# A change to a kernel

A Trainium2 kernel in raw Bass. Each change is traced through the code before it is run; then its result is given, and at the end why.

## The inputs

From the reference program:

~~~python
D_MODEL = 1024
BATCH = 1
SEQ = 256
DEPTH = 1
N_MIXERS = 2
ATT_HEADS = 8
ATT_HEAD_DIM = D_MODEL // ATT_HEADS
MOBA_BLOCK = 256
MOBA_TOPK = 3
MOBA_QUERY_CHUNK = 32
MLSTM_HEADS = 8
MLSTM_DV = D_MODEL // MLSTM_HEADS
MLSTM_DQK = MLSTM_DV // 2
MLSTM_CHUNK = 64
GATE_SOFTCAP = 15.0
D_FF = 4 * D_MODEL
RMS_EPS = 1e-6
N_ATTN_LAYERS = (DEPTH + N_MIXERS - 1) // N_MIXERS
N_MLSTM_LAYERS = DEPTH // N_MIXERS
DEPTH_2 = 2
CHUNK = 64
Q_BLOCK = 128
HEAD_DIM = 64
CONV_WIDTH = D_MODEL // 2
LRU_WIDTH = D_MODEL // 2
CONV_GROUPS = CONV_WIDTH // HEAD_DIM
LRU_HEADS = LRU_WIDTH // HEAD_DIM
SHORT_CONV_K = 3
LRU_CONV_K = 4
RG_C = 8.0
SB_HEADS = D_MODEL // HEAD_DIM
D_FF_2 = ((8 * D_MODEL // 3 + 255) // 256) * 256
N_MOD = 6
EPS = 1e-6
_drawn_inputs = setup_inputs
def setup_inputs(seed=0):
    out = dict(first_inputs(seed))
    for name, value in second_inputs(seed + 1).items():
        if name != "x":
            out[name + "_2"] = value
    return out
def setup_inputs(seed=0):
    import zlib
    import numpy as np
    out = dict(_drawn_inputs(seed))
    spreads = {}
    factors = {'l0_ada_b_2': 2.716,
     'l0_mix_norm_2': 8.0,
     'l0_conv_b_b_2': 64.0,
     'l0_rg_a_w_2': 3.487,
     'l0_rg_a_b_2': 64.0,
     'l0_rg_x_b_2': 64.0,
     'l0_ffn_norm_2': 64.0,
     'l1_ada_b_2': 4.141,
     'l1_mix_norm_2': 64.0,
     'l1_q_norm_2': 64.0,
     'l1_k_norm_2': 64.0,
     'l1_ffn_norm_2': 64.0,
     'l1_w_qkv_2': 2.669,
     'l1_w_out_2': 2.672}
    for name, (base, spread) in spreads.items():
        noise = np.random.default_rng([zlib.crc32(name.encode()), seed]).standard_normal(out[name].shape)
        drawn = base * np.exp(spread * noise) if base else spread * noise
        out[name] = __import__('jax').numpy.asarray(drawn.astype(out[name].dtype))
    for name, factor in factors.items():
        out[name] = (out[name] * factor).astype(out[name].dtype)
    return out
~~~

## The kernel

This version passes the check below. Parts that the changes do not touch are left out, as marked.

~~~python
from contextlib import ExitStack
import concourse.bass as bass
from concourse import mybir
F32 = mybir.dt.float32
F32R = mybir.dt.float32r
ALU = mybir.AluOpType
ACT = mybir.ActivationFunctionType
AX = mybir.AxisListType
P = 128
TOK = 256
NT = TOK // P
D = 1024
KB = D // P
CH = 512
# ... lines 15 to 18 left out
EPS = 1e-6
# ... lines 20 to 23 left out
SB_DH = D // SB_HEADS
# ... lines 25 to 30 left out
NJ_MLP = F_MLP // CH
NJ_SG = F_SG // 256
SC = P + TOK
U_QKV1 = 0
U_WO1 = U_QKV1 + 12
U_MLP = U_WO1 + 4
U_WIN = U_MLP + 4 * NJ_MLP
# ... lines 38 to 43 left out
R_CONV_A, R_CONV_B, R_CONV_BIAS, R_RG_A, R_RG_X, R_LAMBDA, N_ROWS = 0, 3, 7, 8, 9, 10, 11
def steps(text):
    return [(s[0], int(s[1:])) for s in text.split()]
# ... lines 47 to 59 stand in the diff
ADA_ORDER = tuple(range(12)), (0, 1, 2, 3, 4, 5, 8, 9, 6, 7, 10, 11)
QKV_CHUNKS = (0, 2, 1, 3, 4, 5)
# ... lines 62 to 66 left out
def block_program(nc, a, out):
    ctx = ExitStack()
    with ctx:
        def sb(name, shape, dt=F32):
            return ctx.enter_context(nc.sbuf_tensor(name, shape, dt))
        def ps(name, shape):
            return ctx.enter_context(nc.psum_tensor(name, shape, F32))
        def sem(name):
            return ctx.enter_context(nc.semaphore(name))
# ... lines 76 to 82 left out
        xn = sb("xn", [P, NT, D])
# ... lines 84 to 87 left out
        gain = sb("gain", [P, 4, D])
# ... lines 89 to 91 left out
        ones = sb("ones", [P, P])
        neg_dist = sb("neg_dist", [P, SC])
        sb_mask = sb("sb_mask", [P, P])
        cols = sb("cols", [P, LB, 16])
        silu_c = sb("silu_c", [P, KB])
        rg_w = sb("rg_w", [P, 2, LB, P])
        lam = sb("lam", [P, 10, LB])
# ... lines 99 to 104 stand in the diff
        qk_ss = sb("qk_ss", [P, 16])
        qk_rstd = sb("qk_rstd", [P, 16])
        att_max = sb("att_max", [P, 4, 2])
        att_nmax = sb("att_nmax", [P, 4, 2])
# ... lines 109 to 127 left out
        stick_keep, stick_left, stick_new = (gain[:, n, 0:2 * SC] for n in range(3))
# ... lines 129 to 145 left out
        acc = ps("acc", [P, 4, CH])
        ub = ps("ub", [P, 2, CH])
        tp = ps("tp", [P, 2, CH])
        o_bank = [acc[:, b, :] for b in range(4)] + [ub[:, 0, :], ub[:, 1, :], tp[:, 0, :], tp[:, 1, :]]
        def acc_tile(t):
            return acc[:, 2 * t:2 * t + 2, :].rearrange("p b n -> p (b n)")
# ... lines 152 to 160 left out
        def out_pairs(n):
            b = slice(2 * n, 2 * n + 2)
            if n < 2:
# ... lines 164 to 188 stand in the diff
        lo_done = sem("lo_done")
        w_used = sem("w_used")
        half_done = sem("half_done")
        tile0_done = sem("tile0_done")
# ... lines 193 to 198 left out
        ada_out = sem("ada_out")
        ada_gain_done = sem("ada_gain_done")
        consts = sem("consts")
# ... lines 202 to 206 left out
        lam_exp = sem("lam_exp")
        lam_done = sem("lam_done")
# ... lines 209 to 214 stand in the diff
        xn_done = sem("xn_done")
# ... lines 216 to 218 left out
        x_ready = sem("x_ready")
# ... lines 220 to 240 left out
        z_ready = sem("z_ready")
# ... lines 242 to 247 stand in the diff
        so_ready = sem("so_ready")
# ... lines 249 to 257 left out
        post_scaled = sem("post_scaled")
# ... lines 259 to 287 left out
        gains = [a["norm_mix_pre"][0], a["norm_mix_post"][0], a["norm_ffn_pre"][0], a["norm_ffn_post"][0],
                 a["l0_mix_norm_2"], a["l0_ffn_norm_2"], a["l1_mix_norm_2"], a["l1_ffn_norm_2"]]
        H0 = {"mlp": 0, 0: NJ_MLP, 1: NJ_MLP + NJ_SG}
        C0 = {"qkv1": 0, "win": 4, "qkv2": 5}
        T0 = {"qkv1": 0, "win": 1, "qkv2": 2}
        SG_U = (U_SG0, U_SG1)
        S0 = {0: 0, 1: NJ_SG - 1}
        def parts_to(u, i=None, per=0):
            return plus(2 * u, i, 2 * per)
# ... lines 297 to 300 left out
        def _(sp):
# ... lines 302 to 327 left out
            def load_ada(slot, rb, cols_of, before=None, i=None, per=0):
# ... lines 329 to 332 left out
                sp.dma_start(ada_slot[slot].unsqueeze(1), src).then_inc(ada_loaded[slot], 16)
            def load_mix(n):
                if n >= 6:
                    sp.wait_ge(mix_used, n - 5)
                sp.dma_start(mix_slot[n % 6], ada_w[0][:, n // 2, n % 2 * D:(n % 2 + 1) * D]).then_inc(mix_loaded[n % 6], 16)
            def load_gain(n):
                sp.dma_start(gain[:, n % 4, :], gains[n].partition_broadcast(P)).then_inc(gain_loaded[n], 16)
# ... lines 340 to 347 stand in the diff
            proj_T_half(U_QKV1 + 3, qkv1, QKV_CHUNKS[1] * CH + HALF)
# ... lines 349 to 355 left out
            for dst, src in vectors:
                sp.dma_start(dst, src).then_inc(rows_loaded, 16)
            small = []
# ... lines 359 to 365 stand in the diff
                    small.append((rg_w[q, g, :, q], a[name].rearrange("(b e) i j -> e i b j", e=2)[e]))
            for c in range(2, 6):
                for h in range(2):
                    u, col = U_QKV1 + 2 * c + h, QKV_CHUNKS[c] * CH
# ... lines 370 to 440 left out
            for c in range(6):
# ... lines 442 to 448 stand in the diff
            sp.wait_ge(stored, 16 * len(parts))
        @block.gpsimd
        def _(pool):
            n_chain = [0]
            def chained(ins):
                n_chain[0] += 1
                ins.then_inc(pool_chain, 1)
                pool.wait_ge(pool_chain, n_chain[0])
# ... lines 457 to 461 left out
            n_rstd = [0]
            def row_rstd(tiles=(0, 1)):
                for t in tiles:
                    n_rstd[0] += 1
                    pool.wait_ge(sq_done, n_rstd[0])
# ... lines 467 to 480 stand in the diff
            chained(pool.affine_select(out=ident[:, :], in_=ident[:, :], compare_op=ALU.not_equal, fill=1.0,
# ... lines 482 to 488 stand in the diff
                              allow_small_or_imprecise_dtypes=True))
            chained(pool.memset(sb_mask[:, :], 0.0))
            pool.affine_select(out=sb_mask[:, :], in_=sb_mask[:, :], compare_op=ALU.is_ge, fill=NEG, base=-1,
                               pattern=[[-1, P]], channel_multiplier=1).then_inc(consts, 1)
            for lo, n, q0 in ((0, P, 0), (P, TOK, P)):
                part = neg_dist[:, lo:lo + n]
                pool.affine_select(out=part, in_=part, compare_op=ALU.is_ge, fill=NEG, base=q0,
                                   pattern=[[-1, n]], channel_multiplier=1).then_inc(consts, 1)
# ... lines 497 to 510 stand in the diff
            start_sums(1, 2)
            row_rstd()
            pool.wait_ge(ada_gain_done, 3)
            chained(pool.memset(stick_new, 0.0))
            for last in (P - 1, SC - 1, SC + P - 1):
                pool.memset(stick_new[:, last:last + 1], 1.0).then_inc(new_sticks, 1)
            row_rstd()
        @block.scalar
        def _(act):
            n_chain = [0]
            def chained(ins):
                n_chain[0] += 1
                ins.then_inc(act_chain, 1)
                act.wait_ge(act_chain, n_chain[0])
            def split_hi(u, i=None, per=0):
                if u >= U_END:
                    return
                for v in range(2 * u, 2 * u + (1 if u == 0 else 2)):
                    split_part(v, i, per)
            def split_part(v, i=None, per=0):
                act.wait_ge(w_loaded[v % SLOTS], plus(16 * (v // SLOTS + 1), i, 16 * 2 * per // SLOTS))
                if v >= SLOTS:
                    act.wait_ge(w_used, plus(v - SLOTS + 1, i, 2 * per))
                act.activation(w_hi[:, v % SLOTS, :], w_raw[:, v % SLOTS, :], ACT.Copy).then_inc(hi_done, 1)
# ... lines 535 to 542 stand in the diff
            n_norm = [0]
            def norm(u, layer=None, parts=(0, 0, 0, 0)):
                k = n_norm[0]
# ... lines 546 to 553 stand in the diff
                        act.wait_ge(x_ready, 2 * (k - 1) + t + 1)
# ... lines 555 to 594 stand in the diff
                    if layer and c == 10:
                        act.wait_ge(x_ready, 8)
                    act.wait_ge(ada_sum, 12 * layer + n + 1)
                    dst = mod[:, c * CH:(c + 1) * CH] if c < 10 else gate_ffn[:, (c - 10) * CH:(c - 9) * CH]
                    act.activation(dst, sum_bank(12 * layer + n), ACT.Copy).then_inc(ada_out, 1)
# ... lines 600 to 604 left out
            def copy_features(u, bank, dst, b):
                act.wait_ge(w_used, parts_to(u + 2))
                act.activation(dst[:, b:b + 3:2, :], bank.rearrange("p (b n) -> p b n", n=TOK), ACT.Copy).then_inc(cT_a, 1)
            def copy_T(dst, ct, b, scale=1.0):
                act.wait_ge(cT0, ct + 1)
                act.activation(dst[:, b:b + 2, :], chunk_banks(ct)[:, 0, :].rearrange("p (b n) -> p b n", n=TOK),
                               ACT.Copy, scale=scale).then_inc(cT_a, 1)
# ... lines 612 to 617 stand in the diff
                    split_hi(U_QKV1 + n)
                elif step == "X":
                    act.wait_ge(cols_T, 1)
                    act.activation(cols[:, :, 0:N_ROWS], ub[:, 0, 0:64].rearrange("p (b r) -> p b r", r=16)[:, :, 0:N_ROWS],
                                   ACT.Copy).then_inc(cols_done, 1)
# ... lines 623 to 628 stand in the diff
                elif step == "E" and n < 4:
                    copy_features(U_QKV1 + 2 * n, acc[:, 2 * (n % 2), :], qkT, 4 * QKV_CHUNKS[n])
# ... lines 631 to 634 left out
                elif step == "A":
                    act.wait_ge(s_max, n + 1)
                    r = n % 4
                    for t, lo, w in ((0, 0, P), (1, P, TOK)):
                        act.activation(prob[:, r, lo:lo + w], prob[:, r, lo:lo + w], ACT.Exp, scale=DH ** -0.5,
                                       bias=att_nmax[:, r, t:t + 1], accum_out=att_sum[:, r, t:t + 1]).then_inc(s_exp, 1)
                elif step == "W":
                    act.wait_ge(pT_ready, n + 1)
                    act.activation(probT[:, n, :], tp[:, n % 2, 0:SC], ACT.Copy).then_inc(pT_copied, 1)
# ... lines 644 to 651 stand in the diff
                act.wait_ge(w_used, parts_to(u + 2))
                act.activation(gtok, tp[:, :, :], ACT.Relu).then_inc(act_h, 1)
                split_hi(u + 3)
# ... lines 655 to 683 left out
            def win_norm(u):
                n_norm[0] += 1
                act.wait_ge(half_done, 1)
# ... lines 687 to 707 stand in the diff
            win_norm(U_WIN)
            for step, n in LRU_STEPS:
# ... lines 710 to 734 left out
                elif step == "J":
                    act.wait_ge(lru_p, 1)
                    for b in range(LB):
                        last = act.activation(conv_a[:, b, :], uT[:, 4 + b, :], ACT.Copy,
                                              scale=cols[:, b, R_CONV_A + 2:R_CONV_A + 3])
# ... lines 740 to 813 left out
            for step, n in STICK_STEPS:
# ... lines 815 to 822 left out
                elif step == "N":
                    act.wait_ge(qk_ss_done, n + 1)
                    chained(act.activation(qk_rstd[:, :], qk_ss[:, :], ACT.Ln, scale=1.0 / SB_DH, bias=eps[:, 0:1]))
                    act.activation(qk_rstd[:, :], qk_rstd[:, :], ACT.Exp, scale=-0.5).then_inc(qk_rstd_done, 1)
                    if n == 3:
# ... lines 828 to 839 stand in the diff
                    if n >= 2:
                        act.wait_ge(wT_ready, n - 1)
                    act.activation(stick_w[:, n % 2, :].rearrange("p (h n) -> p h n", h=2), z, ACT.Sigmoid,
                                   scale=SB_DH ** -0.5).then_inc(z_beta, 1)
# ... lines 844 to 853 left out
        def _(dve):
            n_chain = [0]
            def chained(ins):
                n_chain[0] += 1
                ins.then_inc(dve_chain, 1)
                dve.wait_ge(dve_chain, n_chain[0])
            def split_lo(u, i=None, per=0):
                if u >= U_END:
                    return
                for v in range(2 * u, 2 * u + 2):
                    split_part(v, i, per)
            def split_part(v, i=None, per=0):
                if v == 1:
                    dve.wait_ge(hi0_done, 1)
                else:
                    dve.wait_ge(hi_done, hi_count(v, i, per))
                n = v % SLOTS
                dve.tensor_tensor(w_lo[:, n, :], w_raw[:, n, :], w_hi[:, n, :].bitcast(F32),
                                  ALU.subtract).then_inc(lo_done, 1)
# ... lines 873 to 877 left out
            n_norm, n_rstd = [0], [0]
            def norm_scale(t, g):
                chained(dve.tensor_tensor(xn[:, t, :], x[:, t, :], g, ALU.mult))
            def norm_rows(t, g, shift):
                n_rstd[0] += 1
                dve.wait_ge(rstd_done, n_rstd[0])
                src, op, by = (x[:, t, :], ALU.mult, g) if shift is None else (xn[:, t, :], ALU.add, shift)
                for g in range(2):
                    c = slice(g * CH, (g + 1) * CH)
                    dve.scalar_tensor_tensor(xn[:, t, c], src[:, c], rstd[:, t:t + 1], by[:, c], ALU.mult,
                                             op).then_inc(xn_done, 1)
            def norm_lo(t, q):
                k = n_norm[0]
                n_norm[0] += t * q
# ... lines 892 to 956 stand in the diff
                dve.wait_ge(norm_scaled, 2)
                norm_rows(1, g, shift)
                split_part(2 * u + 2)
# ... lines 960 to 967 left out
            def add_gated(t, n=None):
                part = columns(n)
                return dve.tensor_tensor(x[:, t, part], x[:, t, part], xn[:, t, part], ALU.add)
            def gated(t, g, n=None):
# ... lines 972 to 982 stand in the diff
                dve.wait_ge(x_ready, 2 * n + 1)
                norm_scale(0, g)
                dve.wait_ge(w_used, parts_to(u_end))
                gate(1, g_mod)
                norm_rows(0, g, shift)
                add_gated(1).then_inc(x_ready, 1)
# ... lines 989 to 1038 left out
            def ada_gain(layer, c, out):
                dve.wait_ge(ada_out, out)
                g = 4 + 2 * layer + (c == 4)
                dve.wait_ge(gain_loaded[g], 16)
                part = mod[:, c * D:(c + 1) * D]
                dve.scalar_tensor_tensor(part, part, 1.0, gain[:, g % 4, :], ALU.add, ALU.mult).then_inc(ada_gain_done, 1)
# ... lines 1045 to 1050 left out
            def copy_features(u, bank, dst, b):
                dve.wait_ge(w_used, parts_to(u + 2))
                dve.tensor_copy(dst[:, b + 1:b + 4:2, :], bank.rearrange("p (b n) -> p b n", n=TOK)).then_inc(cT_v, 1)
            def copy_T(dst, ct, b, scale=1.0):
                dve.wait_ge(cT1, ct + 1)
                dve.tensor_scalar(dst[:, b + 2:b + 4, :], chunk_banks(ct)[:, 1, :].rearrange("p (b n) -> p b n", n=TOK),
                                  scale, None, ALU.mult).then_inc(cT_v, 1)
# ... lines 1058 to 1071 stand in the diff
                dve.wait_ge(lam_exp, 1)
                e, s, s2, q, m = (lam[:, n, :] for n in (1, 3, 4, 5, 6))
                chained(dve.tensor_scalar(lam[:, 2, :], e, 2.0, None, ALU.add))
# ... lines 1075 to 1125 left out
                    dve.wait_ge(o_hi, n + 1)
                    bank_lo(aT_lo[:, n, :], aT_hi[:, n, :], o_bank[n][:, 0:TOK]).then_inc(o_lo, 1)
# ... lines 1128 to 1134 stand in the diff
                    ada(ada_of(j, t), j // 2 + 1, 1 + t, plus(j, i, 2), before, i, 6, 1)
                else:
# ... lines 1137 to 1183 left out
            with dve.Fori(0, (NJ_MLP - 4) // 2) as i:
                for q in range(2):
# ... lines 1186 to 1194 stand in the diff
                for b in range(LB):
                    ins = dve.tensor_scalar(dst[:, b, :], src[:, b, :], cols[:, b, row + width - 1:row + width],
                                            cols[:, b, bias:bias + 1], ALU.mult, ALU.add)
                chained(ins)
            def conv_taps(dst, src, row, width):
                for s in range(1, width):
                    if s > 1:
                        chained(ins)
                    for b in range(LB):
                        w = cols[:, b, row + width - 1 - s:row + width - s]
                        ins = dve.scalar_tensor_tensor(dst[:, b, s:], src[:, b, :TOK - s], w, dst[:, b, s:],
# ... lines 1206 to 1317 left out
            def qk_norm(c):
# ... lines 1319 to 1321 left out
                if c >= 2:
                    dve.wait_ge(cT1, T0["qkv2"] + c - 1)
                dve.tensor_tensor(dst, src, qk_rstd[:, :].unsqueeze(2).broadcast_to([P, 16, SB_DH]),
                                  ALU.mult).then_inc(chunk_v, 1)
            def stick_mask(p):
# ... lines 1327 to 1338 stand in the diff
            for step, n in STICK_STEPS:
                if step == "L":
                    split_part(2 * U_QKV2 + n)
# ... lines 1342 to 1344 left out
                elif step == "E":
# ... lines 1346 to 1356 stand in the diff
                    bank, hi, lo = out_pairs(n)
# ... lines 1358 to 1361 left out
            dve.wait_ge(ada_out, 24)
            gated_out(5, U_END, gate_ffn)
        @block.tensor
        def _(pe):
# ... lines 1366 to 1421 left out
            def down(u, h, i=None, per=0, first=False, lo_count=0, final=False, operand=(hT_hi, hT_lo)):
                if final:
# ... lines 1424 to 1426 left out
                        down_block(2 * u + k, 2 * h + k, t, n, False, False, lo=False, operand=operand)
# ... lines 1428 to 1440 stand in the diff
                    for n in range(2):
                        for k in range(2):
                            hi(1, n, k)
                            last = lo(1, n, k)
                            if n == 1:
                                last.then_inc(w_used, 1)
# ... lines 1447 to 1449 left out
                for k in range(2):
# ... lines 1451 to 1461 left out
                    else:
                        for t in range(NT):
                            for n in range(2):
                                last = down_block(v, 2 * h + k, t, n, first and k == 0, False, operand=operand)
                    last.then_inc(w_used, 1)
            n_norm = [0]
# ... lines 1468 to 1474 stand in the diff
                                            ident[:, :])
# ... lines 1476 to 1589 left out
            def out_unit(u, order, n, operand=None, lo_count=0, parts=(0, 1)):
                c, h = order[n]
                project(u + n, h, lambda t: acc[:, 2 * t + c, :], first=order[0][1], operand=operand, tile0=n == 3,
                        lo_count=lo_count, parts=parts)
            def chunk_T(ct, before):
# ... lines 1595 to 1598 left out
                for g, done in enumerate((cT0, cT1)):
                    for b in range(2):
                        for t in range(NT):
                            last = pe.transpose(chunk_banks(ct)[:, g, b * TOK + t * P:b * TOK + (t + 1) * P],
# ... lines 1603 to 1608 stand in the diff
                return pe.matmul(ub[:, h % 2, P:SC], q[:, P:TOK], k[:, :], start=True, stop=True)
# ... lines 1610 to 1666 left out
            tp_banks = tp[:, 0, :], tp[:, 1, :]
# ... lines 1668 to 1670 left out
            def ada_sums(layer, n0, n1):
                for n in range(n0, n1):
                    c, m = ADA_ORDER[layer][n], 12 * layer + n
                    if m >= 8:
                        pe.wait_ge(ada_out, m - 1)
                    of = mod_next if layer and c < 4 else mod
                    pe.matmul(sum_bank(m), ones[:, :], of[:, c * CH:(c + 1) * CH], start=True,
# ... lines 1678 to 1686 stand in the diff
                if j == 1:
# ... lines 1688 to 1703 left out
            pe.wait_ge(hT_lo_done, NJ_MLP)
# ... lines 1705 to 1711 stand in the diff
                if step == "U" and 1 < n < 10:
                    c = n // 2
                    if n == 2:
                        pe.wait_ge(ada_out, 8)
                    if c == 2:
                        pe.wait_ge(cT_a, C0["win"] + 1)
# ... lines 1718 to 1723 left out
                elif step == "U" and n >= 10:
# ... lines 1725 to 1729 left out
                    out_unit(U_WOUT0, OUT_HI_FIRST, n - 10, (hT_hi, hT_lo) if n < 12 else None,
                             lo_count=y if n % 2 == 0 else 0)
# ... lines 1732 to 1853 left out
~~~

## The check

Each version is built for the chip and then run in the instruction-level simulator with its race detector on. The run must end, and the outputs must be finite and agree with the reference within bounds. A version can fail by a data race, a semaphore race, a deadlock, NaN or inf, wrong values, a read of memory that it has not written, or a refusal by the build. The simulator fills memory that was never written with NaN and refuses most reads of bytes that still belong to an earlier tile.

## Change 1, to the kernel above

~~~diff
--- before.py
+++ after.py
@@ -47,13 +47,13 @@
 ATT_STEPS = steps("""L1 U0 H2 L2 U1 H3 E0 L3 U2 H4 T0 L4 U3 H5 L5 E1 X0 G0 G1 U4 H6 L6 Y0 U5 H7 E2 S0 L7 G2 G3 G4 U6 H8 A0 S1 L8
     U7 H9 E3 L9 W0 A1 S2 U8 H10 W1 G5 L10 A2 S3 G6 U9 H11 E4 W2 L11 A3 S4 G7 U10 H12 W3 G8 L12 A4 S5 G9 G10
     U11 E5 A5 W4 S6 V0 V1 V2 V3 S7 W5 H13 L13 A6 A7 G11 G12 U12 W6 W7 V4 V5 V6 V7 H14 L14 G13 U13 H15 L15 G14
-    U14 H16 L16 G15 U15""")
-STICK_STEPS = steps("""H4 L4 H5 L5 Q0 R0 N0 H6 L6 H7 L7 P4 H8 L8 P5 T0 H9 L9 P6 H10 L10 P7 Q1 R1 N1 H11 L11 P8 H12 L12
-    P9 T1 H13 L13 P10 H14 L14 P11 Q2 R2 N2 H15 L15 P12 H16 L16 P13 T2 H17 L17 P14 H18 L18 P15 Q3 R3 N3 H19 L19
-    P16 S0 H20 M0 L20 G0 A0 P17 T3 S1 H21 M1 L21 G1 A1 P18 S2 W0 H22 M2 L22 G2 A2 C0 P19 S3 W1 H23 M3 L23 G3 A3 E4 C1
-    P20 S4 W2 H24 M4 L24 G4 A4 C2 P21 S5 W3 V0 V1 H25 M5 L25 G5 A5 C3 O0 P22 S6 W4 V2 V3 H26 M6 L26 G6 A6 C4 O1
-    P23 S7 W5 E5 H27 M7 L27 G7 A7 C5 P24 W6 H28 L28 C6 P25 W7 V4 V5 C7 O2 H29 L29 P26 V6 V7 O3 H30 L30
-    P27 H31 L31 P28 H32 P29 H33 P30""")
+    G15 U14 H16 L16 U15""")
+STICK_STEPS = steps("""H4 L4 H5 L5 Q0 R0 N0 H6 L6 H7 L7 P4 H8 L8 P5 T0 B0 H9 L9 P6 H10 L10 P7 Q1 R1 N1 H11 L11 P8 H12 L12
+    P9 T1 B1 H13 L13 P10 H14 L14 P11 Q2 R2 N2 H15 L15 P12 H16 L16 P13 T2 B2 H17 L17 P14 H18 L18 P15 Q3 R3 N3 H19
+    P16 S0 M0 L19 G0 H20 A0 P17 T3 S1 M1 H21 D0 L20 G1 A1 P18 W0 S2 M2 D1 B3 H22 C0 G2 L21 A2
+    P19 W1 S3 M3 D2 H23 C1 G3 L22 A3 P20 W2 S4 M4 D3 H24 C2 E4 G4 L23 A4 P21 W3 S5 V0 V1 M5 D4 H25 C3 G5 L24 A5 O0
+    P22 W4 S6 V2 V3 M6 D5 H26 C4 G6 L25 A6 O1 P23 W5 S7 E5 M7 D6 H27 C5 G7 L26 A7 D7 P24 W6 H28 L27 C6
+    P25 W7 L28 V4 V5 C7 O2 H29 L29 P26 V6 V7 O3 H30 L30 P27 H31 L31 P28 H32 P29 H33 P30""")
 LRU_STEPS = steps("""B6 U0 H2 L2 U1 H3 E0 L3 M6 U2 H4 T0 L4 C0 B7 U3 H5 E1 L5 U4 H6 G0 L6 U5 H7 G1 D0 E2 M7
     L7 U6 H8 L8 D1 U7 H9 L9 Q0 E3 P0 U8 H10 Y0 L10 R0 J0 U9 H11 E4 L11 K0 W0 U10 H12 Z0 L12 Z1
     U11 H13 L13 I0 W1 U12 H14 U13""")
@@ -99,6 +99,7 @@
         sums = sb("sums", [P, 2])
         half_sums = sb("half_sums", [P, 4])
         var = sb("var", [P, 2])
+        log_var = sb("log_var", [P, 2])
         rstd = sb("rstd", [P, 2])
         half = sb("half", [P, 1])
         eps = sb("eps", [P, 1])
@@ -164,25 +165,28 @@
                 return acc[:, n, :].rearrange("p (b n) -> p b n", n=TOK), hT_hi[:, b, :], hT_lo[:, b, :]
             return ub[:, n - 2, :].rearrange("p (b n) -> p b n", n=TOK), aT_hi[:, b, :], aT_lo[:, b, :]
         def sum_bank(m):
-            if 4 <= m < 8:
-                return (acc[:, 1, :], ub[:, 0, :], ub[:, 1, :], acc[:, 2, :])[m - 4]
-            return (tp if m in (0, 1, 8, 9, 10, 11) else ub)[:, m % 2, :]
+            if m < 8:
+                return (tp[:, 1, :] if m < 4 else acc[:, 1, :], ub[:, 0, :], ub[:, 1, :], acc[:, 2, :])[m % 4]
+            return (tp if m < 12 else ub)[:, m % 2, :]
         def ada_of(j, t):
             return 3 * (j % 2) + t
         def blocks_in(banks):
             return banks.rearrange("p a (b n) -> p a b n", n=TOK)
         def blocks_of(banks):
             return banks.rearrange("p a (b n) -> p b a n", n=TOK)
-        NORMS_T = 1, 3, 5
+        NORMS_T = 3, 5
         def norm_banks(k, t):
             if k in NORMS_T:
                 return [acc[:, 2 * t, :], acc[:, 2 * t + 1, :]]
+            if k == 1:
+                return [acc[:, 0, :], acc[:, 1, :]]
             if k == 2:
                 return [tp[:, 0, :], tp[:, 1, :]]
             return [ub[:, 0, :], ub[:, 1, :]] if t else [tp[:, 0, :], tp[:, 1, :]]
         x_loaded = [sem("x_loaded0"), sem("x_loaded1")]
         rows_loaded = sem("rows_loaded")
         small_loaded = sem("small_loaded")
+        gain_spread = sem("gain_spread")
         gain_loaded = [sem(f"gain_loaded{n}") for n in range(8)]
         w_loaded = [sem(f"w_loaded{n}") for n in range(SLOTS)]
         hi_done = sem("hi_done")
@@ -209,6 +213,7 @@
         hi0_done = sem("hi0_done")
         sq_done = sem("sq_done")
         sq_half = sem("sq_half")
+        var_done = sem("var_done")
         x_half = sem("x_half")
         norm_scaled = sem("norm_scaled")
         rstd_done = sem("rstd_done")
@@ -242,6 +247,7 @@
         z_masked = sem("z_masked")
         z_keep = sem("z_keep")
         z_beta = sem("z_beta")
+        z_left = sem("z_left")
         z_w = sem("z_w")
         wT_ready = sem("wT_ready")
         wT_copied = sem("wT_copied")
@@ -340,8 +346,8 @@
             def load_x(t):
                 sp.dma_start(x[:, t, :], a["x"][0, t * P:(t + 1) * P, :]).then_inc(x_loaded[t], 16)
             load_x(0)
-            load_gain(0)
             proj_half(U_QKV1, qkv1, 0, 0)
+            sp.wait_ge(x_loaded[0], 16)
             load_x(1)
             proj_half(U_QKV1 + 1, qkv1, 0, 1)
             proj_T_half(U_QKV1 + 2, qkv1, QKV_CHUNKS[1] * CH)
@@ -359,7 +365,7 @@
             for g, name in enumerate(("l1_q_norm_2", "l1_k_norm_2")):
                 for e in range(2):
                     small.append((qk_gain[SB_DH * e:SB_DH * (e + 1), g:g + 1], a[name].rearrange("(p a) -> p a", a=1)))
-            sp.wait_ge(consts, 1)
+            sp.wait_ge(consts, 2)
             for g, name in enumerate(("l0_rg_a_w_2", "l0_rg_x_w_2")):
                 for e in range(2):
                     q = slice(LRU_HEAD * e, LRU_HEAD * (e + 1))
@@ -442,7 +448,7 @@
                 proj(U_QKV2 + 2 * c, qkv2, QKV_CHUNKS[c] * CH)
             project_out(U_WOUT1, w_out1, OUT_LO_FIRST)
             swiglu(1)
-            parts = ((0, slice(0, D)), (1, slice(0, CH)), (1, slice(CH, D)))
+            parts = [(t, slice(c * CH, (c + 1) * CH)) for t in range(NT) for c in range(2)]
             for n, (t, c) in enumerate(parts):
                 sp.wait_ge(x_ready, 11 + n)
                 sp.dma_start(out[0, t * P:(t + 1) * P, c], x[:, t, c]).then_inc(stored, 16)
@@ -467,14 +473,12 @@
                     chained(pool.tensor_scalar(var[:, t:t + 1], sums[:, t:t + 1], 1.0 / D, EPS, ALU.mult, ALU.add))
                     pool.tensor_tensor(rstd[:, t:t + 1], var[:, t:t + 1], half[:, 0:1], ALU.pow).then_inc(rstd_done, 1)
             n_half = [0]
-            def half_rstd(t, a, b):
+            def half_var(t, h):
                 n_half[0] += 1
+                n_rstd[0] += 1
                 pool.wait_ge(sq_half, n_half[0])
-                chained(pool.tensor_scalar(var[:, t:t + 1], half_sums[:, a:a + 1], EPS, None, ALU.add))
-                n_rstd[0] += 1
-                pool.wait_ge(sq_done, n_rstd[0])
-                chained(pool.tensor_tensor(var[:, t:t + 1], half_sums[:, b:b + 1], var[:, t:t + 1], ALU.add))
-                pool.tensor_tensor(rstd[:, t:t + 1], var[:, t:t + 1], half[:, 0:1], ALU.pow).then_inc(rstd_done, 1)
+                pool.tensor_scalar(var[:, t:t + 1], half_sums[:, 2 * t + h:2 * t + h + 1], EPS, None,
+                                   ALU.add).then_inc(var_done, 1)
             chained(pool.memset(half[:, :], -0.5))
             pool.memset(eps[:, :], EPS)
             chained(pool.memset(ident[:, :], 0.0))
@@ -482,7 +486,6 @@
                                        base=0, pattern=[[-1, P]], channel_multiplier=1))
             pool.memset(rg_w[:, :, :, :], 0.0).then_inc(consts, 1)
             row_rstd()
-            pool.memset(ones[:, :], 1.0).then_inc(consts, 1)
             chained(pool.iota(neg_dist[:, 0:P], pattern=[[1, P]], base=0, channel_multiplier=-1,
                               allow_small_or_imprecise_dtypes=True))
             chained(pool.iota(neg_dist[:, P:SC], pattern=[[1, TOK]], base=-P, channel_multiplier=-1,
@@ -497,14 +500,17 @@
             for step, n in ATT_STEPS:
                 if step == "E" and n < 3:
                     start_sums(0, n)
-            row_rstd((0, 0, 1, 1))
+            half_var(0, 0)
+            half_var(1, 0)
+            half_var(0, 0)
+            half_var(1, 0)
             pool.wait_ge(o_ready, HEADS)
             pool.wait_ge(mix_used, 16)
             start_sums(1, 0, mod_next)
-            half_rstd(0, 0, 1)
-            half_rstd(0, 0, 1)
-            half_rstd(1, 3, 2)
-            half_rstd(1, 2, 3)
+            half_var(0, 0)
+            half_var(0, 0)
+            half_var(1, 1)
+            half_var(1, 0)
             row_rstd()
             pool.wait_ge(xn_done, 16)
             start_sums(1, 1)
@@ -535,8 +541,18 @@
             def splits(u0, u1):
                 for u in range(u0, u1):
                     split_hi(u)
+            n_sq, n_var = [0], [0]
             def row_square(t, src):
+                n_sq[0] += 1
                 act.activation(squares[:, t, :], src, ACT.Square, accum_out=sums[:, t:t + 1]).then_inc(sq_done, 1)
+            def half_rstd(t, h):
+                n_sq[0] += 1
+                n_var[0] += 1
+                act.wait_ge(sq_done, n_sq[0])
+                act.wait_ge(var_done, n_var[0])
+                chained(act.activation(log_var[:, t:t + 1], half_sums[:, 2 * t + h:2 * t + h + 1], ACT.Ln,
+                                       bias=var[:, t:t + 1]))
+                act.activation(rstd[:, t:t + 1], log_var[:, t:t + 1], ACT.Exp, scale=-0.5).then_inc(rstd_done, 1)
             def half_square(t, h, src, done):
                 act.activation(squares[:, t, h * CH:(h + 1) * CH], src, ACT.Square, scale=D ** -0.5,
                                accum_out=half_sums[:, 2 * t + h:2 * t + h + 1]).then_inc(done, 1)
@@ -546,8 +562,6 @@
                 n_norm[0] += 1
                 ada_parts(layer, parts[0], parts[1])
                 for t in range(NT):
-                    if k == 1 and t == 0:
-                        continue
                     if k == 0:
                         act.wait_ge(x_loaded[t], 16)
                     else:
@@ -555,40 +569,25 @@
                     row_square(t, x[:, t, :])
                     if k == 4:
                         split_part(2 * u + 2 + t)
-                    if t == 0 or k in (2, 4):
+                    if t == 0 or k == 4:
                         ada_parts(layer, parts[1 + t], parts[2 + t])
+                    if t == 0 and k == 0:
+                        split_hi(u)
                     if t == 0 and k in (0, 4):
-                        norm_hi(k, 0, u if k == 0 else None)
-                if k in (2, 3, 5):
+                        norm_hi(k, 0)
+                if k in (3, 5):
                     norm_hi(k, 0)
-                if k in (0, 2):
+                if k == 0:
                     split_hi(u + 1)
                 elif k in (3, 5):
                     split_hi(u + 1)
                     ada_parts(layer, parts[2], parts[3])
                 norm_hi(k, 1)
-            def norm_hi(k, t, u=None):
+            def norm_hi(k, t):
                 for g in range(2):
-                    if u is not None and g == 1:
-                        split_hi(u)
                     act.wait_ge(nT_done, 4 * k + 2 * t + g + 1)
                     act.activation(aT_hi[:, 4 * g:4 * g + 4, t * P:(t + 1) * P],
                                    norm_banks(k, t)[g].rearrange("p (b n) -> p b n", n=P), ACT.Copy).then_inc(n_hi, 1)
-            def post_norm(n, u_end):
-                act.wait_ge(tile0_done, n + 1)
-                row_square(0, acc_tile(0))
-                if n == 0:
-                    split_part(2 * u_end + 2)
-                    act.wait_ge(x_ready, 1)
-                    row_square(0, x[:, 0, :])
-                act.wait_ge(w_used, parts_to(u_end))
-                if n == 0:
-                    act.wait_ge(post_scaled, 1)
-                row_square(1, acc_tile(1))
-                if n == 0:
-                    ada_parts(0, 0, 2)
-                    split_part(2 * u_end + 3)
-                    norm_hi(1, 0)
             def ada_parts(layer, n0, n1):
                 for n in range(n0, n1):
                     c = ADA_ORDER[layer][n]
@@ -612,6 +611,7 @@
             def copy_v(u, n):
                 act.wait_ge(w_used, parts_to(u + 2))
                 act.activation(vtok[:, 0, n * CH:(n + 1) * CH], acc[:, 2 * n, :], ACT.Copy).then_inc(v_a, 1)
+            act.dma_start(gain[0:1, 0, :], gains[0].rearrange("(a n) -> a n", a=1)).then_inc(gain_loaded[0], 16)
             norm(U_QKV1)
             for step, n in ATT_STEPS:
                 if step == "H":
@@ -623,6 +623,7 @@
                     act.activation(silu_c[:, :], ub[:, 0, 64:64 + KB], ACT.Silu).then_inc(cols_done, 1)
                     act.wait_ge(cols_done, 1)
                     chained(act.activation(lam[:, 0, :], cols[:, :, R_LAMBDA], ACT.Abs))
+                    act.preload_act_table_set("natural_log_exp_and_others")
                     act.activation(lam[:, 1, :], lam[:, 0, :], ACT.Exp, scale=-1.0).then_inc(lam_exp, 1)
                 elif step == "E" and n == 0:
                     copy_chunk(U_QKV1, acc[:, 0, :], T0["qkv1"])
@@ -644,8 +645,33 @@
                 elif step == "V":
                     act.wait_ge(o_ready, n + 1)
                     act.activation(aT_hi[:, n, :], o_bank[n][:, 0:TOK], ACT.Copy).then_inc(o_hi, 1)
-            post_norm(0, U_MLP)
-            norm(U_MLP)
+            def mlp_norm(u):
+                n_norm[0] += 1
+                act.wait_ge(w_used, parts_to(u - 1))
+                half_square(0, 0, acc[:, 0, :], sq_half)
+                half_square(1, 0, acc[:, 2, :], sq_half)
+                act.wait_ge(tile0_done, 1)
+                half_square(0, 1, acc[:, 1, :], sq_done)
+                half_rstd(0, 1)
+                split_part(2 * u + 2)
+                act.wait_ge(x_half, 1)
+                half_square(0, 0, x[:, 0, 0:CH], sq_half)
+                act.wait_ge(x_ready, 1)
+                half_square(0, 1, x[:, 0, CH:D], sq_done)
+                half_rstd(0, 1)
+                act.wait_ge(post_scaled, 2)
+                half_square(1, 1, acc[:, 3, :], sq_done)
+                half_rstd(1, 1)
+                norm_hi(1, 0)
+                split_part(2 * u + 3)
+                act.wait_ge(x_half, 2)
+                half_square(1, 0, x[:, 1, 0:CH], sq_half)
+                act.wait_ge(x_ready, 2)
+                half_square(1, 1, x[:, 1, CH:D], sq_done)
+                half_rstd(1, 1)
+                ada_parts(0, 0, 2)
+                norm_hi(1, 1)
+            mlp_norm(U_MLP)
             def mlp_first(u):
                 ada_parts(0, 2, 4)
                 split_hi(u + 2)
@@ -687,21 +713,25 @@
                 half_square(0, 0, acc[:, 0, :], sq_half)
                 act.wait_ge(tile0_done, 2)
                 half_square(0, 1, acc[:, 1, :], sq_done)
-                act.wait_ge(x_half, 1)
+                half_rstd(0, 1)
+                act.wait_ge(x_half, 3)
                 half_square(0, 0, x[:, 0, 0:CH], sq_half)
                 act.wait_ge(x_ready, 3)
                 half_square(0, 1, x[:, 0, CH:D], sq_done)
+                half_rstd(0, 1)
                 split_part(2 * u + 2)
                 act.wait_ge(w_used, parts_to(u))
                 half_square(1, 1, acc[:, 3, :], sq_half)
-                act.wait_ge(post_scaled, 3)
+                act.wait_ge(post_scaled, 4)
                 half_square(1, 0, acc[:, 2, :], sq_done)
+                half_rstd(1, 0)
                 norm_hi(2, 0)
                 split_part(2 * u + 3)
-                act.wait_ge(x_half, 2)
+                act.wait_ge(x_half, 4)
                 half_square(1, 0, x[:, 1, 0:CH], sq_half)
                 act.wait_ge(x_ready, 4)
                 half_square(1, 1, x[:, 1, CH:D], sq_done)
+                half_rstd(1, 1)
                 ada_parts(0, 4, 6)
                 norm_hi(2, 1)
                 ada_parts(0, 6, 8)
@@ -828,12 +858,12 @@
                         act.preload_act_table_set("sigmoid_and_others")
                 elif step == "E":
                     copy_v(U_QKV2 + 2 * n, n - 4)
-                elif step == "T":
+                elif step == "B":
                     copy_T(qkT, T0["qkv2"] + n, 4 * QKV_CHUNKS[n], qk_gain[:, n % 2:n % 2 + 1])
                 elif step == "G":
                     act.wait_ge(z_masked, n + 1)
                     if n >= 1:
-                        act.wait_ge(z_w, n)
+                        act.wait_ge(z_left, n)
                     z = ub[:, :, 0:SC]
                     act.activation(stick_keep.rearrange("p (h n) -> p h n", h=2), z, ACT.Sigmoid,
                                    scale=-SB_DH ** -0.5).then_inc(z_keep, 1)
@@ -892,65 +922,67 @@
                 dve.wait_ge(n_hi, 4 * k + 2 * t + q + 1)
                 part = (slice(None), slice(4 * q, 4 * q + 4), slice(t * P, (t + 1) * P))
                 bank_lo(aT_lo[part], aT_hi[part], norm_banks(k, t)[q].rearrange("p (b n) -> p b n", n=P)).then_inc(n_lo, 1)
-            def post_norm_scale(t, g):
+            half = slice(0, CH), slice(CH, D)
+            def scaled(t, h, g):
+                c = half[h]
+                return dve.tensor_tensor(xn[:, t, c], acc[:, 2 * t + h, :], g[:, c], ALU.mult)
+            def added(t, h):
+                c = half[h]
+                return dve.scalar_tensor_tensor(x[:, t, c], xn[:, t, c], rstd[:, t:t + 1], x[:, t, c], ALU.mult, ALU.add)
+            def gained(t, h, g):
+                c = half[h]
+                return dve.tensor_tensor(xn[:, t, c], x[:, t, c], g[:, c], ALU.mult)
+            def mlp_norm(u, g_post, g):
+                dve.wait_ge(sq_half, 1)
+                scaled(0, 0, g_post)
                 dve.wait_ge(sq_done, n_rstd[0] + 1)
-                chained(dve.tensor_tensor(xn[:, t, :], acc_tile(t), g, ALU.mult))
-            def post_norm_add(t, n):
-                dve.wait_ge(rstd_done, n)
-                dve.scalar_tensor_tensor(x[:, t, :], xn[:, t, :], rstd[:, t:t + 1], x[:, t, :], ALU.mult,
-                                         ALU.add).then_inc(x_ready, 1)
-            def post_norm_plain(u_end, g_post, g):
-                dve.wait_ge(tile0_done, 1)
-                post_norm_scale(0, g_post)
+                scaled(0, 1, g_post).then_inc(post_scaled, 1)
                 n_rstd[0] += 1
-                post_norm_add(0, n_rstd[0])
-                dve.wait_ge(w_used, parts_to(u_end))
-                dve.tensor_tensor(xn[:, 1, :], acc_tile(1), g_post, ALU.mult).then_inc(post_scaled, 1)
+                dve.wait_ge(rstd_done, n_rstd[0])
+                dve.wait_ge(post_scaled, 1)
+                added(0, 0).then_inc(x_half, 1)
+                added(0, 1).then_inc(x_ready, 1)
+                dve.wait_ge(sq_half, 2)
+                scaled(1, 0, g_post)
+                dve.wait_ge(w_used, parts_to(u))
+                scaled(1, 1, g_post).then_inc(post_scaled, 1)
                 dve.wait_ge(x_ready, 1)
                 norm_rows(0, g, None)
                 n_rstd[0] += 1
-                dve.wait_ge(post_scaled, 1)
-                post_norm_add(1, n_rstd[0])
-                split_part(2 * u_end + 2)
+                dve.wait_ge(rstd_done, n_rstd[0])
+                dve.wait_ge(post_scaled, 2)
+                added(1, 0).then_inc(x_half, 1)
+                added(1, 1).then_inc(x_ready, 1)
                 norm_lo(0, 0)
                 norm_lo(0, 1)
+                split_part(2 * u + 2)
                 dve.wait_ge(x_ready, 2)
                 norm_rows(1, g, None)
-                split_part(2 * u_end + 3)
+                split_part(2 * u + 3)
                 norm_lo(1, 0)
                 norm_lo(1, 1)
             def win_norm(u, g_post, g, shift):
-                half = slice(0, CH), slice(CH, D)
-                def scaled(t, h):
-                    c = half[h]
-                    return dve.tensor_tensor(xn[:, t, c], acc[:, 2 * t + h, :], g_post[:, c], ALU.mult)
-                def added(t, h):
-                    c = half[h]
-                    return dve.scalar_tensor_tensor(x[:, t, c], xn[:, t, c], rstd[:, t:t + 1], x[:, t, c], ALU.mult, ALU.add)
-                def gained(t, h):
-                    c = half[h]
-                    return dve.tensor_tensor(xn[:, t, c], x[:, t, c], g[:, c], ALU.mult)
                 def residual(t):
                     n_rstd[0] += 1
                     dve.wait_ge(rstd_done, n_rstd[0])
-                    dve.wait_ge(post_scaled, 2 + 2 * t)
+                    dve.wait_ge(post_scaled, 3 + 2 * t)
                     added(t, 0).then_inc(x_half, 1)
                     added(t, 1).then_inc(x_ready, 1)
-                    dve.wait_ge(x_half, 1 + t)
-                    gained(t, 0)
+                    dve.wait_ge(x_half, 3 + t)
+                    gained(t, 0, g)
                     dve.wait_ge(x_ready, 3 + t)
-                    gained(t, 1).then_inc(norm_scaled, 1)
-                dve.wait_ge(sq_half, 1)
-                scaled(0, 0)
+                    gained(t, 1, g).then_inc(norm_scaled, 1)
+                dve.wait_ge(sq_half, 5)
+                scaled(0, 0, g_post)
                 dve.wait_ge(sq_done, n_rstd[0] + 1)
-                scaled(0, 1).then_inc(post_scaled, 1)
+                scaled(0, 1, g_post).then_inc(post_scaled, 1)
                 residual(0)
                 dve.wait_ge(half_done, 2)
-                scaled(1, 0).then_inc(post_scaled, 1)
+                scaled(1, 0, g_post).then_inc(post_scaled, 1)
                 dve.wait_ge(norm_scaled, 1)
                 norm_rows(0, g, shift)
-                dve.wait_ge(sq_half, 3)
-                scaled(1, 1).then_inc(post_scaled, 1)
+                dve.wait_ge(sq_half, 7)
+                scaled(1, 1, g_post).then_inc(post_scaled, 1)
                 norm_lo(0, 0)
                 residual(1)
                 norm_lo(0, 1)
@@ -972,11 +1004,14 @@
                 gate(t, g, n)
                 return add_gated(t, n)
             def gated_out(n, u_end, g_mod):
+                dve.wait_ge(half_done, n)
+                gated(0, g_mod, 0).then_inc(x_ready, 1)
                 dve.wait_ge(tile0_done, n + 1)
-                gated(0, g_mod).then_inc(x_ready, 1)
+                gated(0, g_mod, 1).then_inc(x_ready, 1)
+                dve.wait_ge(half_done, n + 1)
+                gated(1, g_mod, 0).then_inc(x_ready, 1)
                 dve.wait_ge(w_used, parts_to(u_end))
-                for c in range(2):
-                    gated(1, g_mod, c).then_inc(x_ready, 1)
+                gated(1, g_mod, 1).then_inc(x_ready, 1)
             def gated_norm(n, u_end, g_mod, g, shift):
                 dve.wait_ge(tile0_done, n + 1)
                 gated(0, g_mod).then_inc(x_ready, 1)
@@ -1058,14 +1093,18 @@
             def copy_v(u, n):
                 dve.wait_ge(w_used, parts_to(u + 2))
                 dve.tensor_copy(vtok[:, 1, n * CH:(n + 1) * CH], acc[:, 2 * n + 1, :]).then_inc(v_v, 1)
-            dve.wait_ge(gain_loaded[0], 16)
             for t in range(NT):
-                dve.wait_ge(x_loaded[t], 16)
-                norm_rows(t, gain[:, 0, :], None)
+                n_rstd[0] += 1
+                dve.wait_ge(rstd_done, n_rstd[0])
+                for c in range(2):
+                    dve.wait_ge(gain_spread, c + 1)
+                    dve.scalar_tensor_tensor(xn[:, t, c * CH:(c + 1) * CH], x[:, t, c * CH:(c + 1) * CH], rstd[:, t:t + 1],
+                                             acc[:, 2 + c, :], ALU.mult, ALU.mult).then_inc(xn_done, 1)
                 if t == 0:
+                    split_part(0)
                     dve.wait_ge(w_loaded[1], 16)
                     dve.tensor_copy(w_hi[:, 1, :], w_raw[:, 1, :]).then_inc(hi0_done, 1)
-                    split_lo(U_QKV1)
+                    split_part(1)
                 norm_lo(t, 0)
                 norm_lo(t, 1)
             def lambda_columns():
@@ -1128,7 +1167,7 @@
             dve.wait_ge(gain_loaded[1], 16)
             dve.wait_ge(gain_loaded[2], 16)
             dve.wait_ge(mix_used, 16)
-            post_norm_plain(U_MLP, gain[:, 1, :], gain[:, 2, :])
+            mlp_norm(U_MLP, gain[:, 1, :], gain[:, 2, :])
             def ada_third(j, t, i=None):
                 before = 3 * j - 2 + t if j > 1 else max(2 * j + t - 1, 0)
                 if t < 2:
@@ -1186,9 +1225,10 @@
                     mlp_slice(U_MLP + 6 + 4 * q, 2 + q, i)
             for j in range(NJ_MLP - 2, NJ_MLP):
                 mlp_slice(U_MLP + 4 * j - 2, j)
-            split_lo(U_WIN)
+            split_part(2 * U_WIN)
+            ada_gain(0, 1, 4)
+            split_part(2 * U_WIN + 1)
             dve.wait_ge(gain_loaded[3], 16)
-            ada_gain(0, 1, 4)
             dve.wait_ge(ada_gain_done, 1)
             win_norm(U_WIN, gain[:, 3, :], G_M, SH_M)
             def conv_last(dst, src, row, width, bias):
@@ -1327,12 +1367,17 @@
                 dve.wait_ge(z_ready, p + 1)
                 diag = ub[:, :, :].rearrange("p a (b n) -> p (a b) n", n=TOK)[:, :, 0:P]
                 dve.tensor_tensor(diag, diag, sb_mask[:, :].unsqueeze(1).broadcast_to([P, 4, P]), ALU.add).then_inc(z_masked, 1)
+            def stick_left_of(p):
+                n = 2 * SC - 1
+                if p >= 1:
+                    dve.wait_ge(z_w, p)
+                dve.wait_ge(z_keep, p + 1)
+                dve.tensor_tensor_scan(stick_left[:, 0:n][:, ::-1], stick_keep[:, 1:n + 1][:, ::-1],
+                                       stick_new[:, 0:n][:, ::-1], 1.0, ALU.mult, ALU.max).then_inc(z_left, 1)
             def stick_weights(p):
                 n = 2 * SC - 1
                 w = stick_w[:, p % 2, :]
-                dve.wait_ge(z_keep, p + 1)
-                chained(dve.tensor_tensor_scan(stick_left[:, 0:n][:, ::-1], stick_keep[:, 1:n + 1][:, ::-1],
-                                               stick_new[:, 0:n][:, ::-1], 1.0, ALU.mult, ALU.max))
+                dve.wait_ge(z_left, p + 1)
                 dve.wait_ge(z_beta, p + 1)
                 dve.tensor_tensor(w[:, 0:n], w[:, 0:n], stick_left[:, 0:n], ALU.mult).then_inc(z_w, 1)
             dve.wait_ge(new_sticks, 3)
@@ -1346,11 +1391,13 @@
                     copy_v(U_QKV2 + 2 * n, n - 4)
                 elif step == "N":
                     qk_norm(n)
-                elif step == "T":
+                elif step == "B":
                     copy_T(qkT, T0["qkv2"] + n, 4 * QKV_CHUNKS[n], qk_gain[:, n % 2:n % 2 + 1])
                 elif step == "M":
                     stick_mask(n)
                 elif step == "A":
+                    stick_left_of(n)
+                elif step == "D":
                     stick_weights(n)
                 elif step == "O":
                     dve.wait_ge(so_hi, n + 1)
@@ -1428,13 +1475,13 @@
                     def lo(t, n, k):
                         return pe.matmul(acc[:, 2 * t + n, :], operand[1][:, 2 * h + k, t * P:(t + 1) * P],
                                          w_hi[:, (2 * u + k) % SLOTS, n * CH:(n + 1) * CH], start=False, stop=k == 1)
-                    for n, k in ((0, 0), (0, 1), (1, 0))[:3 if lo_count else 2]:
+                    for n, k in ((0, 0), (0, 1)):
                         hi(0, n, k)
                     if lo_count:
                         pe.wait_ge(hT_lo_done, lo_count)
                     lo(0, 0, 0)
                     lo(0, 0, 1).then_inc(half_done, 1)
-                    for k in range(1 if lo_count else 0, 2):
+                    for k in range(2):
                         hi(0, 1, k)
                     lo(0, 1, 0)
                     lo(0, 1, 1).then_inc(tile0_done, 1)
@@ -1468,7 +1515,7 @@
             def norm_T(k, t):
                 for g, bank in enumerate(norm_banks(k, t)):
                     pe.wait_ge(xn_done, 4 * k + 2 * t + g + 1)
-                    if k == 2 and t == 1:
+                    if k in (1, 2) and t == 1:
                         pe.wait_ge(n_lo, 4 * k + g + 1)
                     for b in range(4):
                         last = pe.transpose(bank[:, b * P:(b + 1) * P], xn[:, t, (4 * g + b) * P:(4 * g + b + 1) * P],
@@ -1603,6 +1650,11 @@
                                                 tokbuf[:, par, t, (2 * g + b) * P:(2 * g + b + 1) * P], ident[:, :])
                     last.then_inc(done, 1)
             pe.wait_ge(consts, 1)
+            pe.wait_ge(gain_loaded[0], 16)
+            for n in range(2):
+                pe.matmul(acc[:, 2 + n, :], ones[0:1, :], gain[0:1, 0, n * CH:(n + 1) * CH], start=True,
+                          stop=True).then_inc(gain_spread, 1)
+            pe.wait_ge(consts, 2)
             first_unit(U_QKV1, (acc[:, 0, :], acc[:, 1, :]))
             def scores(h, q, k):
                 pe.matmul(ub[:, h % 2, 0:P], q[:, 0:P], k[:, 0:P], start=True, stop=True)
@@ -1678,9 +1730,8 @@
                               stop=True).then_inc(ada_sum, 1)
             pe.wait_ge(consts, 2)
             pe.wait_ge(mix_used, 16)
-            ada_sums(0, 0, 4)
-            pe.wait_ge(ada_out, 2)
-            entry(U_MLP, tp_banks)
+            ada_sums(0, 0, 3)
+            entry(U_MLP, tp_banks, before_T1=lambda: ada_sums(0, 3, 4), tile1_out=1)
             pe.wait_ge(ada_out, 4)
             def mlp_slice(j, i=None):
                 u = U_MLP + 4 * j - 2
@@ -1705,7 +1756,7 @@
             down(U_WIN - 2, 0, operand=last_h)
             down(U_WIN - 1, 1, final=True, operand=last_h)
             pe.wait_ge(ada_used, 22)
-            pe.wait_ge(post_scaled, 2)
+            pe.wait_ge(post_scaled, 3)
             ada_sums(0, 4, 7)
             entry(U_WIN, (acc[:, 0, :], acc[:, 1, :]), before_T1=lambda: ada_sums(0, 7, 8), tile1_out=5)
             for step, n in LRU_STEPS:
~~~

### Trace

1. The hunks in order.
 - Step lists: ATT moves G15 before U14. STICK renames DVE/ACT T to B, adds D, moves M, L, H, W and C.
 - Buffers: `log_var` [P,2] added.
 - `sum_bank` and `norm_banks`: m<4 now map to tp1, ub0, ub1, acc2; norm 1 uses acc0 and acc1 for both tiles.
 - Semaphores: `gain_spread`, `var_done`, `z_left` added.
 - SP: `load_gain(0)` removed; small loads wait consts 2 instead of 1; four output parts.
 - Pool: `half_rstd` becomes `half_var`; `pool.memset(ones[:, :], 1.0).then_inc(consts, 1)` removed; the half sequence is rewritten.
 - ACT: `half_rstd` by Ln/Exp, `norm` trimmed, a one-row gain DMA, a table preload, `mlp_norm`, `win_norm` thresholds, B step, `z_left` wait.
 - DVE: `mlp_norm`, `win_norm`, `gated_out` in halves, first norm reading acc2 and acc3, split order, `stick_left_of` apart from `stick_weights`.
 - PE: order inside the final `down`, the wait in `norm_T`, a gain broadcast with `ones`, `ada_sums` split, post_scaled 3.

2. Half-norm counts on `sq_half`. ACT in `mlp_norm` raises it for (0,0), (1,0), (0,0), (1,0): 1 to 4. `win_norm` raises it for (0,0), (0,0), (1,1), (1,0): 5 to 8. Pool calls `half_var` with exactly that sequence. DVE waits 1 and 2, then 5 and 7, where 7 is (1,1). Closed.

3. Does ACT combine the right two halves? `half_rstd(1, 0)` reads half_sums[:,2] with var[:,1], and var[:,1] was last written by `half_var(1, 1)`, column 3. `half_rstd(0, 1)` reads column 1 with var from column 0. Could the next `half_var(1, 0)` overwrite var[:,1] before `half_rstd(1, 1)` reads it? That fourth call needs sq_half 4, raised by a square that waits `x_half` 2; DVE raises that only after waiting the rstd in question. Closed by that wait.

4. `post_scaled` and `x_half`. mlp raises post_scaled to 1 and 2. win raises 3 for (0,1), 4 for (1,0), 5 for (1,1). `residual(t)` waits `3 + 2 * t`, i.e. 3 and 5; ACT waits 4 before squaring acc2; PE waits 3 before the sums and entry. x_half is 1 and 2, then 3 and 4, with waits 1, 2, 3, 4. All agree.

5. Norm 1 transposes tile 0 into acc0 and acc1, which held the projection. The first transpose waits `xn_done`. DVE's `norm_rows(0, g, None)` comes after `x_ready` 1, which follows both `scaled(0, ...)` reads through post_scaled 1 and ACT's squares through rstd. For tile 1, `if k in (1, 2) and t == 1:` waits n_lo, so DVE has read the bank after ACT. Closed.

6. Stick steps. DVE meets A0, D0, A1, D1, B3, A2, D2. A p waits z_w p, raised by D p-1, which stands earlier on DVE. G n waits z_left n, raised by A n-1, protecting `stick_keep`. D p waits z_left p+1. No cycle shows. Score-bank reuse rests on PE lines that are left out.

7. Output parts. `gated_out` raises x_ready four times in the order (0,0), (0,1), (1,0), (1,1), and SP waits `11 + n` for n = 0..3 in the same order. Closed.

8. The gain broadcast. ACT's DMA writes gain[0:1, 0, :] and raises gain_loaded[0] to 16; PE waits 16. The right operand is therefore written. PSUM: acc2 and acc3, 512 fp32 each, one bank each, both with start set. The Trainium skill's PSUM page allows one input of a VectorE instruction from PSUM; the new `scalar_tensor_tensor` takes x from SBUF, rstd as a pointer scalar, and acc as its only PSUM tensor. Legal.

9. The left operand is `ones[0:1, :]`. Who writes it? The old writer was Pool's `pool.memset(ones[:, :], 1.0).then_inc(consts, 1)`, after the rg_w memset and `row_rstd()`. The diff deletes it. Is it added back earlier? Pool's opening after the change reads in full: half, eps, ident memset, ident affine_select, rg_w memset, `row_rstd()`, iota, sb_mask, neg_dist. No line writes `ones`. Among the plus lines of ACT, DVE, SP and PE, the only mention of `ones` is the new matmul itself. An unchanged second writer would have to lie in left-out lines; none printed exists.

10. What do the new waits expect? PE takes `wait_ge(consts, 1)`, uses `ones`, then `wait_ge(consts, 2)` before `first_unit`. SP waits consts 2 before overwriting rg_w. Both fit a sequence in which a `ones` memset raises 1 and rg_w raises 2. Pool actually raises: rg_w 1, sb_mask 2, neg_dist 3 and 4. So consts 1 now stands for rg_w and says nothing about `ones`.

11. Does PE stall instead of reading? The rg_w memset depends only on Pool's own chain, so consts reaches 1. The gain DMA is issued at the head of the ACT stream with no wait. Both PE waits pass, and the matmul `pe.matmul(acc[:, 2 + n, :], ones[0:1, :], gain[0:1, 0, ...])` issues, reading 128 elements of SBUF that no printed line wrote. They hold NaN fill. If the read itself were let through, acc2 and acc3 would be NaN, then xn, then everything after.

12. Could a hang come sooner? consts now tops out at 4 instead of 5. Any left-out wait for 5, for neg_dist, would never pass. Such a wait is not printed, and the neg_dist consumer belongs to the attention steps, after the first norm. PE's `consts` 2 is still reached: Pool's `row_rstd()` needs only ACT's squares of x, which wait on x_loaded. The broadcast matmul precedes this in any case.

13. Ranking. First, on every schedule: the broadcast matmul reads `ones`, whose only printed writer was deleted. NaN in the outputs is the consequence of the same fault, and a hang on consts 5 is only possible and later. The counters of the norms, the stick split and the stores close. The forecast is a failure by a read of never-written SBUF, with NaN on the way as the nearest alternative report.

Verdict before the run: it reads memory that it has not written, or goes out of bounds (chance of passing: 4 in 100).

### Result

The version read memory that it had not written, or went out of bounds.

~~~text
RuntimeError: Attempt to read data for sbuf tensor ones (id: 21) accessed memory that's uninitialized
~~~

## Trying a fix

Step 9 found this fault: the message's `ones` (id 21) is the left operand of the broadcast matmul, and its printed memset was deleted. A repair must write it before `consts` 1. Directly ahead of the `rg_w` memset, that count also still covers `half`, `eps` and `ident`.

~~~diff
--- before.py
+++ after.py
@@ -485,4 +485,5 @@
             chained(pool.affine_select(out=ident[:, :], in_=ident[:, :], compare_op=ALU.not_equal, fill=1.0,
                                        base=0, pattern=[[-1, P]], channel_multiplier=1))
+            pool.memset(ones[:, :], 1.0).then_inc(consts, 1)
             pool.memset(rg_w[:, :, :, :], 0.0).then_inc(consts, 1)
             row_rstd()
~~~

Count 1 now follows the write of `ones`, and count 2 follows the clearing of `rg_w`, which is what the PE and SP waits expect. The total returns to 5, so left-out waits likely keep their meaning. No buffer or semaphore is added. The remaining risk is a second fault in the reordered norms or stick steps that the early stop hid; the printed counts of both close, so a pass is much the likelier outcome. Chance of passing: 88 in 100.

The patched version failed with a data race.

~~~text
RaceCondition: Single-core race (core 0)
READ(var) without proper synchronization with prior op WRITE(var) which is Pool instruction #30, but this READ is only synchronized with Pool instructions through #29.
Prior Instruction I-910 :  PL TensorScalarPtr wait:S[sq_half]>=3 out=[dt.float32@var_set:[[2, 128], [1, 1]]] in=[dt.float32@half_sums_set:[[4, 128], [1, 1]], 0.000001] op0=AluOpType.add reverse0=False op1=AluOpType.bypass reverse1=False apply_transpose=False is_tensor_scalar_addr=False is_scalar_tensor_tensor=False is_tensor_tensor_scan=False negate_second_output=False  update:S[var_done]++1
Current Instruction I-1171 : ACT Activation wait:S[var_done]>=2 out=[dt.float32@log_var_set:[[2, 128], [1, 1]]] in=[dt.float32@half_sums_set+1:[[4, 128], [1, 1]], dt.float32@var_set:[[2, 128], [1, 1]], 1, 0] func=ActivationFunctionType.Ln  update:S[act_chain]++1
~~~

### A second try, on top of the first

The first fault is gone: the broadcast ran, and a race that the early stop hid now shows. Pool serves `var_done` 1 to 4 for tiles 0, 1, 0, 1, but ACT in `mlp_norm` calls `half_rstd` for tiles 0, 0, 1, 1. Its second call waits `var_done` 2, raised by the `half_var(1, 0)` of the accumulator half. It reads `var[:, 0]`, which Pool #30, the instruction waiting `sq_half` 3, writes while raising `var_done` to 3. The ACT wait reaches only #29. Step 3 checked the overwrite of `var[:, 1]`, not this pairing. ACT must wait for 3 before that call. Calls three and four wait 3 and 4, which cover their writers, 2 and 4. `win_norm` serves 0, 0, 1, 1 on both engines, so it needs nothing.

~~~diff
--- before.py
+++ after.py
@@ -660,4 +660,5 @@
                 act.wait_ge(x_ready, 1)
                 half_square(0, 1, x[:, 0, CH:D], sq_done)
+                act.wait_ge(var_done, 3)
                 half_rstd(0, 1)
                 act.wait_ge(post_scaled, 2)
~~~

ACT raises `sq_half` to 3 before the new wait, and Pool needs only that and its two earlier calls to raise `var_done` to 3, so no cycle arises. The wait for 2 inside `half_rstd` then passes at once. No count changes. The opening norm and the gain broadcast have run without a report; what remains is a further hidden fault in the later norms, the stick split or the output halves, whose printed counts close. Chance of passing: 83 in 100.

The patched version passed the check.

The run confirms both hunks together, in the simulator and not on a chip; the second was never run without the first. The patch cures both faults and gives up no part of the change, since ACT waits only for a variance it needs. Passing the count into `half_rstd` would do the same. The first forecast's "the printed counts of both close" is false: the second `half_rstd(0, 1)` waits `var_done` 2 and needs 3.

## Why change 1 failed

Two rules decide the case. The first comes from the first message: a matmul's read of an SBUF operand must follow a write of those bytes. Before the change the printed early PE lines did not need `ones`, and the sums that did need it waited `consts` 2, which its memset raised.

The second comes from the race report and the code: where one producer raises a shared semaphore by 1 at each write, as Pool does `var_done`, count n stands for the n-th write by the producer, whichever tile that write serves. Before the change Pool itself read the variance it had written, in `row_rstd` for this norm and in `half_rstd` for the next, behind its own `chained` wait, so no count had to be matched across engines for that read.

By the code, a chip would be harmed by both. It would multiply the gain by whatever SBUF held, and it could form the second `rstd[:, 0:1]` from a half variance of the accumulator instead of `x` (not run).

The trace in hindsight. The forecast was right. Step 9 decided it.

Step 12, "needs only ACT's squares of x, which wait on x_loaded": tile 1's square also stands behind `norm_hi(k, 0)`, which waits `nT_done` 1. If those transposes lie in the left-out `first_unit`, behind `consts` 2, then `consts` 2, raised by sb_mask after `row_rstd()`, closes a likely hang (not run). The first try's memset removes it, because rg_w then raises 2.

Step 13, "The counters of the norms", was said to close; the run of the first try showed that it does not. Step 3 checked that a later write could not overwrite `var[:, 1]` too early, but did not ask whether each `var_done` value stands for the tile that ACT reads.

The first result settles the left-out-writer doubt of step 9.

To carry over. When a change moves a buffer's first read earlier and removes or renumbers an increment on a shared semaphore, recount which write each value stands for, and compare the order of calls on producer and consumer.
